# A change to a kernel

A Trainium2 kernel in raw Bass. Each change is traced through the code before it is run; then its result is given, and at the end why.

## The inputs

From the reference program:

~~~python
D_MODEL = 1024
BATCH = 1
SEQ = 512
DEPTH = 2
HEAD_DIM = 64
N_HEADS = D_MODEL // HEAD_DIM
N_MIXERS = 4
GROUP_HEADS = N_HEADS // N_MIXERS
GROUP_WIDTH = GROUP_HEADS * HEAD_DIM
D_FF = 4 * D_MODEL
NORM_EPS = 1e-6
Q_BLOCK = 128
NEG_INF = -1e30
FORCE = 1e30
TINY = 1e-30
N_BUCKETS = 32
MAX_DISTANCE = 128
N_BIAS_HEADS = 3 * GROUP_HEADS
MOBA_BLOCK = 256
MOBA_TOPK = 3
MOBA_Q_CHUNK = 64
NSA_KV_DIM = HEAD_DIM
CMP_LEN = 32
CMP_STRIDE = 16
CMP_HIDDEN = 256
SLC_LEN = 64
SLC_TOPN = 4
WINDOW = 512
DIFF_HALF = HEAD_DIM // 2
SPLIT_SIZES = ((GROUP_WIDTH,) * 3
               + (GROUP_WIDTH,) * 3
               + (GROUP_WIDTH,)
               + (NSA_KV_DIM,) * 6
               + (3 * GROUP_HEADS,)
               + (GROUP_WIDTH,) * 3)
D_IN = sum(SPLIT_SIZES)
D_FF_2 = 2816
D_POOL = 256
POOL_WINDOWS = (2, 4, 8, 16)
POOL_GROUP = D_POOL // len(POOL_WINDOWS)
D_CONV = 256
CONV_WIDTH = 3
NA_HEADS = 8
NA_HEAD_DIM = 64
D_NA = NA_HEADS * NA_HEAD_DIM
def setup_inputs(seed=0):
    out = dict(first_inputs(seed))
    for name, value in second_inputs(seed + 1).items():
        if name != "x":
            out[name + "_2"] = value
    return out
def setup_inputs(seed=0):
    import zlib
    import numpy as np
    out = dict(_drawn_inputs(seed))
    spreads = {}
    factors = {'cmp_pos_k': 23.094,
     'cmp_pos_v': 3.044,
     'diff_lambda': 15.2,
     'pool_scale_2': 3.249,
     'rpb_2': 64.0}
    for name, (base, spread) in spreads.items():
        noise = np.random.default_rng([zlib.crc32(name.encode()), seed]).standard_normal(out[name].shape)
        drawn = base * np.exp(spread * noise) if base else spread * noise
        out[name] = jnp.asarray(drawn.astype(out[name].dtype))
    for name, factor in factors.items():
        out[name] = (out[name] * factor).astype(out[name].dtype)
    return out
~~~

## The kernel

This version passes the check below. Parts that the changes do not touch are left out, as marked.

~~~python
import math
from collections import namedtuple
from contextlib import ExitStack
import numpy as np
import concourse.bass as bass
from concourse import mybir
ALU = mybir.AluOpType
ACT = mybir.ActivationFunctionType
AX = mybir.AxisListType
F32 = mybir.dt.float32
F32R = mybir.dt.float32r
P = 128
# ... lines 13 to 20 left out
PAIRS = HEADS // 2
# ... lines 22 to 106 left out
UNITS = [Unit("nsa", pair, pair, t, branch) for pair in range(PAIRS) for t in range(NT) for branch in range(2)]
UNITS += [Unit("stick", 2 + pair, pair, t, 0) for pair in range(PAIRS) for t in range(NT)]
UNITS += [Unit("diff", 4 + pair, pair, t, hh) for pair in range(PAIRS) for hh in range(2) for t in range(NT)]
UNITS += [Unit("moba", 6 + pair, pair, t, 0) for pair in range(PAIRS) for t in range(NT)]
N_UNITS = len(UNITS)
N_STEPS = N_UNITS + 3
STAGES_A = 8
FIRST = [min(u for u, x in enumerate(UNITS) if x.stage == stage) for stage in range(STAGES_A)]
LAST = [max(u for u, x in enumerate(UNITS) if x.stage == stage) for stage in range(STAGES_A)]
CHUNK = [4, 5, 0, 1, 6, 7, 2, 3]
STICKS = range(FIRST[2], LAST[3] + 1)
RING = 4
def ring_slot(u):
    if u < STICKS.start:
        return u % RING
    if u in STICKS:
        return 1 + (u - STICKS.start) % (RING - 1)
    return (0, 3, 1, 2)[(u - STICKS.stop) % RING]
SLOT_OF = [ring_slot(u) for u in range(N_UNITS)]
HELD_BY = [max([v for v in range(u) if SLOT_OF[v] == SLOT_OF[u]], default=None) for u in range(N_UNITS)]
LOGITS_HELD = max(u for u in range(STICKS.start) if SLOT_OF[u] == 0)
# ... lines 128 to 140 left out
MAPS1 = NORMS1 = TRS1 = 2 * N_UNITS
def columns(**widths):
    at, out = 0, {}
# ... lines 144 to 152 left out
def emit(nc, x_in, weights, const_in, bucket_in, par1_in, par2_in, table_in, rpb_in, out):
    with ExitStack() as ctx:
        def sb(name, shape, dtype=F32):
            return ctx.enter_context(nc.sbuf_tensor(name, shape, dtype))
        def sem(name):
            return ctx.enter_context(nc.semaphore(name))
# ... lines 159 to 203 left out
        ring = cut(2 * RING * SEQ).rearrange("p (b s) -> p b s", b=2 * RING)
        score, prob = ring[:, 0:2, :], ring[:, 2:2 * RING, :]
# ... lines 206 to 233 left out
        def logits_of(u):
            return logits[(u - FIRST[2]) % 2]
# ... lines 236 to 239 left out
        def tiles_of(unit):
            return (unit.t + 1) * P
# ... lines 242 to 268 left out
        h1v = sb("h1v", [P, 2, HEADS, CMP_PAD])
        vc_diag = sb("vc_diag", [P, GROUP])
        cmp_bias = sb("cmp_bias", [P, NT, HEADS, CMP_PAD])
        cmp_mask = sb("cmp_mask", [P, NT, HEADS, CMP_PAD])
        pc = sb("pc", [P, NT, HEADS, CMP_PAD])
        pcg = sb("pcg", [P, NT, HEADS, CMP_PAD])
        beats = score[:, 0, :].rearrange("p (b n) -> p b n", b=2)
        centre_row = sb("centre_row", [1, SEQ], F32R)
        ones_row = sb("ones_row", [1, P], F32R)
        tab33 = sb("tab33", [N_BUCKETS + 1, 12])
        def bank(name):
            return ctx.enter_context(nc.psum_tensor(name, [P, SEQ], F32))
        acc = [bank("acc0"), bank("acc1")]
        scp = [bank("score0"), bank("score1")]
        trp = [bank("trans0"), bank("trans1")]
        outp, spare = bank("outp"), bank("spare")
        w_loaded = [sem(f"w_loaded{s}") for s in range(SLOTS)]
        pieces_done = sem("pieces_done")
        evacuated = [sem("evacuated0"), sem("evacuated1")]
        const_rest = sem("const_rest")
        const_loaded, x_loaded, table_loaded = sem("const_loaded"), sem("x_loaded"), sem("table_loaded")
        par_loaded, rpb_loaded = sem("par_loaded"), sem("rpb_loaded")
        split_done, high_done = sem("split_done"), sem("high_done")
        op_raw, op_hi, op_lo = sem("op_raw"), sem("op_hi"), sem("op_lo")
        last_squared = sem("last_squared")
        centre_summed, centre_ready, centre_out, first_centred = (
            sem("centre_summed"), sem("centre_ready"), sem("centre_out"), sem("first_centred"))
        squares_added, ln_total, mean_squared, var_ready = (
            sem("squares_added"), sem("ln_total"), sem("mean_squared"), sem("var_ready"))
        hid_ready, relu_ready = sem("hid_ready"), sem("relu_ready")
        bias_stored = sem("bias_stored")
        rows_stored, t5_loaded, stored = sem("rows_stored"), sem("t5_loaded"), sem("stored")
        pe_end, act_end, dve_end, pool_end = sem("pe_end"), sem("act_end"), sem("dve_end"), sem("pool_end")
        x_turned, vec_ready, vec_copied, tab_set, zeroed = (sem("x_turned"), sem("vec_ready"), sem("vec_copied"),
                                                            sem("tab_set"), sem("zeroed"))
        scaled_hi, scaled_lo, out_done = sem("scaled_hi"), sem("scaled_lo"), sem("out_done")
        squared, summed, rstd_ready = sem("squared"), sem("summed"), sem("rstd_ready")
        chunk_squared, square_added = sem("chunk_squared"), sem("square_added")
        stat_ready, ln_stat_ready = sem("stat_ready"), sem("ln_stat_ready")
        ln_summed, ln_squared, ln_var, ln_rstd, ln_scaled = (
            sem("ln_summed"), sem("ln_squared"), sem("ln_var"), sem("ln_rstd"), sem("ln_scaled"))
        lam_dots, lam_exps = sem("lam_dots"), sem("lam_exps")
        v_ready = sem("v_ready")
        v_turned, v_copied = sem("v_turned"), sem("v_copied")
        bias_loaded = [None if a is None else sem(f"bias_loaded{n}") for n, a in enumerate(stage_bias)]
        bias_ready = sem("bias_ready")
# ... lines 315 to 321 stand in the diff
        ns_turned, ns_keys, blocks_ready, hid_sq, hid_poly, hid_exp, gelu_ready = (
            sem("ns_turned"), sem("ns_keys"), sem("blocks_ready"), sem("hid_sq"),
            sem("hid_poly"), sem("hid_exp"), sem("gelu_ready"))
        cmp_kv, cmp_copied, cmp_scores, cmp_shift, cmp_exp, pc_ready, pc_turned, pc_copied, imp_ready = (
            sem("cmp_kv"), sem("cmp_copied"), sem("cmp_scores"), sem("cmp_shift"), sem("cmp_exp"),
            sem("pc_ready"), sem("pc_turned"), sem("pc_copied"), sem("imp_ready"))
        gate_exp = sem("gate_exp")
        silu_ready = sem("silu_ready")
        pooled, pool_mm = sem("pooled"), sem("pool_mm")
        pair_read = sem("pair_read")
        out_turned, out_copied = sem("out_turned"), sem("out_copied")
        def big_pad(n, wide):
            return big[:, n * wide:(n + 1) * wide]
        block = ctx.enter_context(nc.Block())
        def settle(eng, *waits):
            waits = [(s, eng.compute_val(value)) for s, value in waits]
            eng.wait_ge(const_loaded, 16)
            for s, value in waits:
                eng.wait_ge(s, value)
        def begin(eng, stage):
            settle(eng, *[(end, stage) for end in (pe_end, act_end, dve_end, pool_end)])
        def finish(eng, end):
            eng.drain().then_inc(end, 1)
        @block.sync
        def _(sp):
            first = CONST["neg_rows"][1]
            sp.dma_start(const[:, 0:first], const_in[:, 0:first]).then_inc(const_loaded, 16)
            sp.dma_start(space[:, 0:2 * NT, :].rearrange("p (t h) s -> p t (h s)", t=NT),
                         x_in.rearrange("(t p) d -> p t d", p=P)).then_inc(x_loaded, 16)
            def piece(offset, width, slot, split):
                if split is not None:
                    sp.wait_ge(split_done, split)
                sp.dma_start(wraw[:, slot, 0:width], bass.AP(weights.tensor, offset, [[width, P], [1, width]])
                             ).then_inc(w_loaded[slot], 16)
            size = P * PIECE
            for s in range(SLOTS):
                piece(s * size, PIECE, s, None)
            sp.dma_start(const[:, first:], const_in[:, first:]).then_inc(const_rest, 16)
            with sp.Fori(1, DEPTH * ROUNDS1) as r:
                for s in range(SLOTS):
                    piece(r * (SLOTS * size) + s * size, PIECE, s, r * SLOTS + s - SLOTS + 1)
            ffn = []
            for n, r_gu in zip(PARTS2, R_GU):
                ffn += [(r_gu, PIECE), (R_DOWN, n * P)]
            runs = ffn + [(NA_PIECES // SLOTS + R_OUT, PIECE)] + ffn
            layer_size = sum(k * SLOTS * P * w for k, w in runs)
# ... lines 368 to 380 left out
        def _(pe):
# ... lines 382 to 438 left out
            def norm(n, rnd):
                keep_warm(rnd, 12)
                settle(pe, (stat_ready, n))
# ... lines 442 to 444 left out
            def layer_norm(m, rnd):
                keep_warm(rnd, 8)
                settle(pe, (ln_total, m * 2 + 1))
                pe.matmul(scp[0][:, :], ones, stat, start=True, stop=True).then_inc(ln_summed, 1)
                settle(pe, (ln_total, m * 2 + 2))
# ... lines 450 to 465 left out
            def attention(layer):
# ... lines 467 to 526 left out
                settle(pe, (hid_out, layer + 1))
# ... lines 528 to 570 left out
                def scores(u):
                    x = UNITS[u]
                    width = tiles_of(x)
# ... lines 574 to 590 left out
                def turn(u):
                    x = UNITS[u]
# ... lines 593 to 596 left out
                    for b in range(1 if x.kind == "diff" else 2):
                        pe.wait_ge(normed, at + (2 * u + 2 if x.kind == "diff" else 2 * u + b + 1))
                        for j in range(x.t + 1):
                            mm = pe.transpose(trp[b][:, j * P:(j + 1) * P],
                                              ring[:, 2 * SLOT_OF[u] + b, j * P:(j + 1) * P], ident)
                        mm.then_inc(transposed, 2 if x.kind == "diff" else 1)
                def values(u):
                    x = UNITS[u]
                    if u == FIRST[x.stage]:
                        if x.kind != "nsa":
                            pe.wait_ge(v_copied, layer * 6 + (x.stage - 1))
                        if x.stage > 0:
                            pe.wait_ge(stage_read, layer * STAGES_A + x.stage)
# ... lines 610 to 651 left out
                for i in range(N_STEPS):
                    if i < N_UNITS:
# ... lines 654 to 657 left out
                    elif halves > 0:
# ... lines 659 to 665 left out
                    if 2 <= i < N_UNITS + 2:
# ... lines 667 to 699 left out
            def neighbourhood(layer):
# ... lines 701 to 716 left out
                def turn(u):
                    n = NA_TILES[u % NT][1]
                    for hh in range(2):
                        pe.wait_ge(normed, nb + (2 * u + hh + 1))
# ... lines 721 to 760 left out
                for i in range(2):
                    settle(pe, (pooled, layer * 2 + i + 1))
# ... lines 763 to 804 left out
            with pe.Fori(0, DEPTH) as layer:
# ... lines 806 to 809 left out
                settle(pe, (stat_ready, layer * 2 + 1))
# ... lines 811 to 847 left out
        def _(act):
# ... lines 849 to 864 left out
            def centred_squares(m, gp):
                act.wait_ge(centre_summed, m + 1)
                copy(centre_row[:, :], scp[0][0:1, :], -1.0 / P).then_inc(centre_ready, 1)
                for k in range(NC):
                    if k < 2:
                        act.wait_ge(first_centred, m + 1)
                    else:
                        settle(act, (evacuated[k % 2], gp + (k // 2 + 1)), (squares_added, m * (NC - 1) + (k - 1)))
# ... lines 873 to 893 left out
            def attention(layer):
                at = layer * MAPS1
                done = layer * (ROUNDS1 * SLOTS)
                def high_for(n):
                    slot = n % SLOTS
                    settle(act, (w_loaded[slot], layer * (ROUNDS1 * 16) + (n // SLOTS * 16 + 32)),
                           (pieces_done, done + (n + 1)))
                    copy(wH[:, slot, :], wraw[:, slot, :]).then_inc(high_done, 1)
                def out_of(name):
# ... lines 903 to 907 left out
                    elif name[0] in "qk":
# ... lines 909 to 912 left out
                    elif name[0] == "p":
# ... lines 914 to 979 left out
                act.wait_ge(pc_turned, layer * 2 + 2)
                copy(pcT, trp[0][:, :]).then_inc(pc_copied, 1)
                out_of("q2")
                high_for(A_AT["q2"])
                load_stage_bias(1)
                def exponential(u):
                    x, pb = UNITS[u], 2 * SLOT_OF[u]
                    width = tiles_of(x)
                    if x.kind == "stick":
                        act.wait_ge(transposed, at + 2 * (HELD_BY[u] + 1))
                        act.wait_ge(biased, at + (2 * u + 2))
                        t = ring[:, pb:pb + 2, 0:width]
                        act.activation(t, logits_of(u)[:, :, 0:width], ACT.Abs)
                        act.drain()
                        act.activation(t, t, ACT.Exp, scale=-1.0)
                        act.drain()
                        act.activation(t, t, ACT.Ln, bias=one_col).then_inc(exped, 2)
                        return
                    for b in range(2):
                        m = (2 * u + b) % STATS
                        act.wait_ge(biased, at + (2 * u + b + 1))
                        a = ring[:, pb + b, 0:width]
                        act.activation(a, a, ACT.Exp, bias=negmax[:, m:m + 1], scale=-1.0,
                                       accum_out=denom[:, m:m + 1]
                                       ).then_inc(exped, 1)
                def stick_weights(u):
                    x, pb = UNITS[u], 2 * SLOT_OF[u]
                    t = ring[:, pb:pb + 2, 0:tiles_of(x)]
                    act.wait_ge(sb_arg, layer * (PAIRS * NT) + (u - FIRST[2] + 1))
                    act.activation(t, t, ACT.Exp).then_inc(normed, 2)
                def turned_out(u):
                    x = UNITS[u]
                    width = tiles_of(x)
                    if u >= 1:
                        act.wait_ge(pv_done, at + 2 * u)
                    for b in range(1 if x.kind == "diff" else 2):
                        act.wait_ge(transposed, at + (2 * u + 2 if x.kind == "diff" else 2 * u + b + 1))
                        copy(probT[:, b, 0:width], trp[b][:, 0:width]).then_inc(pt_ready, 2 if x.kind == "diff" else 1)
                def mix_high(n):
                    k = MIX_ORDER[n]
                    if n == 0:
                        act.wait_ge(pieces_done, done + R_ATT * SLOTS)
                    if k in (6, 7):
                        act.wait_ge(df_done, layer * PAIRS + (k - 5))
                    else:
                        act.wait_ge(stage_read, layer * STAGES_A + (CHUNK.index(k) + 1))
                    copy(opH[:, k, :], mixT[:, k, :]).then_inc(mix_hi, 1)
# ... lines 1027 to 1036 stand in the diff
                            high_for(A_AT[name])
                    for core in range(2, 6):
                        if i == PIECE_STEP.get(f"v{core}", -2) + 3:
                            values_by_key(core)
                    for stage, step in ((4, 17), (5, 25), (6, 33), (7, 41)):
                        if i == step:
                            load_stage_bias(stage)
                    if i == 4:
                        act.wait_ge(lam_dots, layer + 1)
                        act.activation(lam2, lam_tmp, ACT.Exp).then_inc(lam_exps, 1)
                    for pair in range(PAIRS):
                        if i == LAST[4 + pair] + 4:
                            act.wait_ge(stage_read, layer * STAGES_A + (5 + pair))
                            act.activation(rows[:, 0, :], mixT[:, 6 + pair, :], ACT.Square).then_inc(df_sq, 1)
                        if i == LAST[4 + pair] + 6:
                            act.wait_ge(df_sum, layer * PAIRS + pair + 1)
                            power(rows[:, 1, :], spare[:, :], 1.0 / HEAD, lam_eps, df_rstd)
                    for n, step in enumerate(HIGH_STEP):
                        if i == step:
                            mix_high(n)
                    for y, step in enumerate(HALF_STEP):
                        if i == step + 1 and closes_piece(y):
                            high_for(R_ATT * SLOTS + half_from(y) // NC)
                mix_high(NC - 1)
                for y, step in enumerate(HALF_STEP):
                    if step + 1 >= N_STEPS and closes_piece(y):
                        high_for(R_ATT * SLOTS + half_from(y) // NC)
                gps = layer * GPS1 + (GP_SETUP + 12 + NC // 2)
                for k in range(NC):
                    settle(act, (evacuated[k % 2], gps + (k // 2 + 1)))
                    act.activation(scaledH[:, k, :], xT[:, k, :], ACT.Copy, scale=p1("norm_mlp")[:, k:k + 1]
                                   ).then_inc(scaled_hi, 1)
                    if k >= 3:
                        settle(act, (square_added, layer * (NC - 1) + (k - 2)))
                    act.activation(stat if k == 0 else chunk_squares[:, k % 2, :], xT[:, k, :], ACT.Square
                                   ).then_inc(chunk_squared, 1)
                    if (k + 1) * OUT_B // NC > k * OUT_B // NC:
                        high_for(R_ATT * SLOTS + OUT_A + k * OUT_B // NC)
                finish(act, act_end)
            def neighbourhood(layer):
                mb = layer * (2 * NA_UNITS) + DEPTH * MAPS1
                tb = layer * (2 * NA_UNITS) + DEPTH * TRS1
                def out_of(n):
                    name = NA_ORDER[n]
                    act.wait_ge(pieces_done, layer * (ROUNDS2 * SLOTS) + ((ROUND_B2 + ROUND_NA) * SLOTS + n + 1))
                    q, kk, _ = na_qkv(int(name[1]))
# ... lines 1083 to 1087 left out
                    elif name[0] == "k":
                        copy(kk.rearrange("p (c r) -> p r c", r=GRID_H), by_row).then_inc(done, 1)
                    elif name[0] == "v":
# ... lines 1091 to 1097 left out
                def exponential(u):
                    width = NA_KEYS[u % NT]
                    for hh in range(2):
# ... lines 1101 to 1104 left out
                        act.activation(prob[:, m % 4, 0:width], score[:, hh, 0:width], ACT.Exp,
                                       bias=negmax[:, m % STATS:m % STATS + 1], scale=-1.0,
                                       accum_out=denom[:, m % STATS:m % STATS + 1]).then_inc(exped, 1)
                def turned_out(u):
                    width = NA_KEYS[u % NT]
                    for hh in range(2):
                        if u >= 1:
                            act.wait_ge(pv_done, tb + (2 * u))
                        act.wait_ge(transposed, tb + (2 * u + hh + 1))
                        copy(probT[:, hh, 0:width], trp[hh][:, 0:width]).then_inc(pt_ready, 1)
                out_of(0)
                out_of(1)
                for i in range(NA_STEPS):
# ... lines 1118 to 1123 left out
                    if 1 <= i <= NA_UNITS:
                        turned_out(i - 1)
# ... lines 1126 to 1131 left out
            def ffn(stage, rounds, count, m, at, which):
                def gate(r, j, src):
                    settle(act, (pieces_done, r * SLOTS + rounds * SLOTS + 2 * j + 1),
# ... lines 1135 to 1179 left out
            with act.Fori(0, DEPTH) as layer:
# ... lines 1181 to 1188 left out
                with act.Fori(0, PARTS1) as part:
                    gps = layer * GPS1 + part * GP_PART1 + (GP_SETUP + GP_MLP)
                    for j in range(PART):
                        settle(act, (evacuated[j % 2], gps + (j // 2 + 1)))
                        act.activation(hidH[:, j, :], evac[:, j % 2, :], ACT.Square).then_inc(relu_ready, 1)
                settle(act, (evacuated[1], layer * GPS1 + (GPS1 + GP_SETUP)))
# ... lines 1195 to 1230 left out
        def _(dve):
# ... lines 1232 to 1240 left out
            def low_parts(src, n):
                for k in range(NC):
                    settle(dve, (op_hi, n * NC + k + 1))
# ... lines 1244 to 1251 left out
            def add_centred(rounds, m, scale):
                for d in range(NC):
                    add_tile(rounds, d // SLOTS, d % SLOTS, scale)
                    if d == 2:
                        dve.drain()
                        dve.wait_ge(centre_out, m + 1)
                        for k in range(2):
                            ins = dve.tensor_tensor(xT[:, k, :], scp[1][:, :], xT[:, k, :], ALU.add)
# ... lines 1260 to 1264 left out
                    if d == 2:
                        dve.wait_ge(ln_squared, m * NC + 2)
                        dve.tensor_tensor(square_sum, chunk_squares[:, 0, :], chunk_squares[:, 1, :], ALU.add
# ... lines 1268 to 1272 left out
                dve.tensor_tensor(stat, stat, xT[:, NC - 1, :], ALU.add).then_inc(ln_total, 1)
                add_square(m, NC - 1, ln_total)
            def add_square(m, k, done=None):
                dve.drain()
                dve.wait_ge(ln_squared, m * NC + (k + 1))
                dve.tensor_tensor(square_sum, square_sum, chunk_squares[:, k % 2, :], ALU.add
                                  ).then_inc(done or squares_added, 1)
            def layer_norm(m, which, at):
                gains = [p2("ln_g")[:, which * NC + k:which * NC + k + 1] for k in range(NC)]
                biases = [p2("ln_b")[:, which * NC + k:which * NC + k + 1] for k in range(NC)]
                def centre(k):
                    dve.scalar_tensor_tensor(xT[:, k, :], scp[0][:, :], -1.0 / D_MODEL, xT[:, k, :], ALU.mult, ALU.add)
# ... lines 1285 to 1301 left out
                for k in range(NC):
                    settle(dve, (op_hi, at * NC + k + 1))
                    dve.scalar_tensor_tensor(opL[:, k, :], xT[:, k, :], biases[k], opH[:, k, :].bitcast(F32),
                                             ALU.add, ALU.subtract).then_inc(op_lo, 1)
# ... lines 1306 to 1310 left out
            def attention(layer):
# ... lines 1312 to 1318 left out
                def build_blocks():
                    settle(dve, (evacuated[0], gp + 1))
                    src = side[:, 0, :]
                    dve.tensor_tensor(blocks[:, :, 0:N_CMP],
                                      bass.AP(src.tensor, src.offset, [list(src.ap[0]), [1, CMP_LEN], [CMP_STRIDE, N_CMP]]),
                                      p1("pos").unsqueeze(2).to_broadcast([P, CMP_LEN, N_CMP]), ALU.add)
# ... lines 1325 to 1336 left out
                def compressed_bias():
                    settle(dve, (t5_loaded, layer * 16 + 16))
# ... lines 1339 to 1352 left out
                dve.tensor_scalar(gates, gates, 1.0, None, ALU.add)
# ... lines 1354 to 1362 left out
                dve.tensor_scalar(g, g, 0.044715, 1.0, ALU.mult, ALU.add)
# ... lines 1364 to 1366 left out
                dve.tensor_scalar(g, g, 1.0, None, ALU.add)
# ... lines 1368 to 1383 left out
                dve.tensor_tensor(flat(pcg), trp[0][:, :].rearrange("p (a n) -> p a n", n=CMP_PAD)[:, :, 0:N_CMP],
                                  flat(cmp_bias), ALU.add)
# ... lines 1386 to 1388 left out
                dve.tensor_tensor(flat(pcg), flat(pcg), spread(cmax), ALU.subtract).then_inc(cmp_shift, 1)
                split_for(A_AT["k1"])
                dve.wait_ge(cmp_exp, layer + 1)
                dve.tensor_tensor(flat(pc), flat(pc), flat(cmp_mask), ALU.mult)
                dve.drain()
                dve.tensor_reduce(csum, flat(pc), AX.X, ALU.add)
                dve.drain()
                dve.tensor_scalar(csum, csum, TINY, None, ALU.max)
                dve.drain()
                dve.reciprocal(csum, csum)
                dve.drain()
                dve.tensor_tensor(flat(pc), flat(pc), spread(csum), ALU.mult).then_inc(pc_ready, 1)
                dve.drain()
                dve.tensor_tensor(pcg[:, :, :, 0:N_CMP].rearrange("p t h n -> p (t h) n"), flat(pc),
                                  gates_of(0), ALU.mult).then_inc(pc_ready, 1)
                split_for(A_AT["v2"])
                dve.wait_ge(imp_ready, layer + 1)
                dve.tensor_tensor(imp, scp[0][:, 0:NT * N_SLC].rearrange("p (t j) -> p t j", t=NT),
                                  c("past").rearrange("p (t j) -> p t j", t=NT), ALU.mult)
                dve.drain()
                dve.tensor_tensor(imp, imp, c("force").rearrange("p (t j) -> p t j", t=NT), ALU.add)
                dve.drain()
                shape = [P, NT, N_SLC, N_SLC]
                mine, other = imp.unsqueeze(3).to_broadcast(shape), imp.unsqueeze(2).to_broadcast(shape)
                more = beats[:, 0, :].rearrange("p (t j i) -> p t j i", t=NT, j=N_SLC)
                same = beats[:, 1, :].rearrange("p (t j i) -> p t j i", t=NT, j=N_SLC)
                dve.tensor_tensor(more, other, mine, ALU.is_gt)
                dve.tensor_tensor(same, other, mine, ALU.is_equal)
                dve.drain()
                dve.tensor_tensor(beats[:, 1, :].rearrange("p (t j) -> p t j", t=NT),
                                  beats[:, 1, :].rearrange("p (t j) -> p t j", t=NT),
                                  c("earlier").unsqueeze(1).to_broadcast([P, NT, N_SLC * N_SLC]), ALU.mult)
                dve.drain()
                dve.tensor_tensor(beats[:, 0, :], beats[:, 0, :], beats[:, 1, :], ALU.add)
                dve.drain()
                dve.tensor_reduce(rank, more, AX.X, ALU.add)
                dve.drain()
                dve.tensor_scalar(sel_neg, rank, float(SLC_TOPN), NEG, ALU.is_ge, ALU.mult)
                dve.drain().then_inc(sel_done, 1)
                split_for(A_AT["q2"])
                def add_bias(u):
                    x = UNITS[u]
                    width = tiles_of(x)
                    for b in range(2):
                        m = (2 * u + b) % STATS
                        waits = [(scores_ready, at + (2 * u + b + 1))]
# ... lines 1435 to 1442 stand in the diff
                            continue
                        if x.kind == "nsa" and x.part == 0:
                            waits.append((sel_ready, layer * (2 * PAIRS * NT) + (2 * (x.pair * NT + x.t) + b + 1)))
                            bias = sel_bias[:, b, 0:width]
                        else:
# ... lines 1448 to 1453 stand in the diff
                        dve.tensor_tensor_reduce(ring[:, 2 * SLOT_OF[u] + b, 0:width], scp[b][:, 0:width], bias, -1.0, 3e38,
                                                 ALU.add, ALU.min, negmax[:, m:m + 1]).then_inc(biased, 1)
                def weigh(u):
                    x, pb = UNITS[u], 2 * SLOT_OF[u]
                    width = tiles_of(x)
                    dve.wait_ge(exped, at + (2 * u + 2))
                    if x.kind == "stick":
                        t = ring[:, pb:pb + 2, 0:width]
                        z = logits_of(u)[:, :, 0:width]
                        dve.scalar_tensor_tensor(t, z, 0.0, t, ALU.max, ALU.add)
                        dve.drain()
                        for hh in range(2):
# ... lines 1466 to 1474 stand in the diff
                    dve.tensor_scalar(denom[:, col], denom[:, col], TINY, None, ALU.max)
                    dve.drain()
                    dve.reciprocal(recip[:, col], denom[:, col])
                    dve.drain()
                    if x.kind == "nsa":
                        first = (1 + x.part) * HEADS + x.pair * 2
                        dve.tensor_tensor(recip[:, col], recip[:, col], gates[:, x.t, first:first + 2], ALU.mult)
                        dve.drain()
                    if x.kind == "diff":
                        dve.tensor_tensor(recip[:, col], recip[:, col], lam_pair, ALU.mult)
                        dve.drain()
                        one, two = ring[:, pb, 0:width], ring[:, pb + 1, 0:width]
                        dve.tensor_scalar(two, two, recip[:, m + 1:m + 2], None, ALU.mult)
                        dve.drain()
                        dve.scalar_tensor_tensor(one, one, recip[:, m:m + 1], two, ALU.mult, ALU.subtract
                                                 ).then_inc(normed, 2)
                        return
                    for b in range(2):
                        a = ring[:, pb + b, 0:width]
                        dve.tensor_scalar(a, a, recip[:, m + b:m + b + 1], None, ALU.mult).then_inc(normed, 1)
                def heads_of(stage):
                    dve.wait_ge(pv_done, at + 2 * (LAST[stage] + 1))
                    dve.tensor_scalar(mixT[:, CHUNK[stage], :], outp[:, :], 1.0, None, ALU.mult
                                      ).then_inc(stage_read, 1)
                def lam_products():
                    lv = p1("lam").rearrange("p (a b d) -> p a b d", a=2, b=2)
                    dve.tensor_tensor(lam_prod.rearrange("p (a d) -> p a d", a=2), lv[:, :, 0, :], lv[:, :, 1, :], ALU.mult)
                    dve.drain()
                    dve.tensor_reduce(lam_tmp, lam_prod.rearrange("p (a d) -> p a d", a=2), AX.X, ALU.add
                                      ).then_inc(lam_dots, 1)
                def lam_factors():
                    dve.wait_ge(lam_exps, layer + 1)
                    dve.scalar_tensor_tensor(lam_one, lam2[:, 0:1], p1("lam_init")[:, 0:1], lam2[:, 1:2], ALU.add,
                                             ALU.subtract)
                    dve.drain()
                    dve.scalar_tensor_tensor(lam_scale, lam_one, -1.0, lam_one, ALU.mult, ALU.max)
                    dve.drain()
                    dve.tensor_scalar(lam_scale, lam_scale, 1.0, None, ALU.max)
                    dve.drain()
                    dve.reciprocal(lam_scale, lam_scale)
                    dve.drain()
                    dve.tensor_tensor(lam_one, lam_one, lam_scale, ALU.mult)
                    dve.tensor_scalar(lam_eps, lam_scale, lam_scale, NORM_EPS, ALU.mult, ALU.mult)
                    dve.tensor_tensor(subln, p1("subln"), p1("lam_init")[:, 1:2], ALU.mult)
                def mix_low(n):
                    k = MIX_ORDER[n]
                    dve.wait_ge(mix_hi, layer * NC + (n + 1))
                    dve.tensor_tensor(opL[:, k, :], mixT[:, k, :], opH[:, k, :].bitcast(F32), ALU.subtract
                                      ).then_inc(mix_lo, 1)
                def add_group(group):
# ... lines 1525 to 1529 left out
                    dve.tensor_tensor(xT[:, d, :], acc[m % 2][:, :], xT[:, d, :], ALU.add).then_inc(evacuated[m % 2], 1)
                def scaled_low(k):
                    settle(dve, (scaled_hi, layer * NC + (k + 1)))
# ... lines 1533 to 1535 left out
                for i in range(N_STEPS):
                    if i < N_UNITS:
                        add_bias(i)
                    if 1 <= i <= N_UNITS:
# ... lines 1540 to 1582 left out
            def neighbourhood(layer):
# ... lines 1584 to 1591 left out
                def add_bias(u):
# ... lines 1593 to 1596 left out
                    for hh in range(2):
                        m = 2 * u + hh
                        waits = [(scores_ready, mb + (m + 1))]
                        if hh == 0:
                            waits.append((bias_ready, layer * (3 * NA_PAIRS) + (3 * pair + part + 1)))
                        if u >= 1:
                            waits.append((exped, mb + (m - 1)))
                        settle(dve, *waits)
                        to, src = (a.rearrange("p (k r) -> p k r", r=GRID_H)
                                   for a in (score[:, hh, 0:NA_KEYS[t]], scp[hh][:, 0:NA_KEYS[t]]))
                        dve.tensor_tensor_reduce(to, src, bias[:, hh, :, 0:n].rearrange("p r k -> p k r"), -1.0, 3e38,
                                                 ALU.add, ALU.min, negmax[:, m % STATS:m % STATS + 1]
                                                 ).then_inc(biased, 1)
                def normalise(u):
                    m = 2 * u
                    col = slice(m % STATS, m % STATS + 2)
                    dve.wait_ge(exped, mb + (m + 2))
# ... lines 1614 to 1617 left out
                    for hh in range(2):
                        a = prob[:, (m + hh) % 4, 0:NA_KEYS[u % NT]]
                        dve.tensor_scalar(a, a, recip[:, (m + hh) % STATS:(m + hh) % STATS + 1], None, ALU.mult
                                          ).then_inc(normed, 1)
# ... lines 1622 to 1626 left out
                def convolve(i):
# ... lines 1628 to 1638 left out
                    for k in (1, 2):
                        dve.scalar_tensor_tensor(y, z[:, k:k + SEQ], w[:, k:k + 1], y, ALU.mult, ALU.add)
# ... lines 1641 to 1658 left out
            def add_tile(rounds, r, j, scale):
# ... lines 1660 to 1662 left out
                if scale is None:
                    ins = dve.tensor_tensor(x, acc[j % 2][:, :], x, ALU.add)
                else:
                    ins = dve.scalar_tensor_tensor(x, x, scale, acc[j % 2][:, :], ALU.mult, ALU.add)
# ... lines 1667 to 1726 left out
            with dve.Fori(0, DEPTH) as layer:
# ... lines 1728 to 1733 left out
                with dve.Fori(0, PARTS1) as part:
                    rounds = layer * ROUNDS1 + part * R_PART1 + ROUND_MLP
                    tiles = layer * (PARTS1 * PART) + part * PART
                    for j in range(PART):
                        waits = [(pieces_done, rounds * SLOTS + (j + 1)), (rstd_ready, layer * 2 + 2)]
                        if j >= 2:
                            waits.append((relu_ready, tiles + (j - 1)))
                        settle(dve, *waits)
# ... lines 1742 to 1770 left out
        def _(pool):
            def add_squares(layer, gp):
                for k in range(NC - 1):
                    settle(pool, (evacuated[k % 2], gp + (k // 2 + 1)))
# ... lines 1775 to 1778 left out
                    if k > 0:
                        pool.tensor_tensor(stat, stat, to, ALU.add)
                settle(pool, (last_squared, layer + 1))
                pool.drain()
                pool.tensor_tensor(stat, stat, last_square, ALU.add)
                pool.drain().then_inc(stat_ready, 1)
            def add_centred(stage, m, gp):
                begin(pool, stage)
                settle(pool, (first_centred, m + 1))
                pool.tensor_tensor(stat, xT[:, 0, :], xT[:, 1, :], ALU.add)
                for k in range(2, NC - 1):
                    settle(pool, (evacuated[k % 2], gp + (k // 2 + 1)))
                    pool.drain()
                    pool.tensor_tensor(stat, stat, xT[:, k, :], ALU.add)
                pool.drain().then_inc(ln_stat_ready, 1)
                finish(pool, pool_end)
            def window_means(i):
                border = max(POOL_WINDOWS)
                wide = SEQ + 2 * border
                space4 = mixT[:, 0:4, :].rearrange("p i s -> p (i s)")
                pads = [space4[:, n * wide:(n + 1) * wide] for n in range(3)]
                for pad in pads:
                    pool.memset(pad, 0.0)
                pool.drain()
                pool.tensor_copy(pads[0][:, border:border + SEQ], side[:, i, :])
                pool.drain()
                at, done = 0, 0
                for w in POOL_WINDOWS[0:2 * i + 2]:
                    lo, hi = (1, 0) if w == 2 else (w // 4, w // 4)
                    to = 1 if at != 1 else 2
                    span = slice(border // 2, wide - border // 2)
                    pool.tensor_tensor(pads[to][:, span], pads[at][:, span.start - lo:span.stop - lo],
                                       pads[at][:, span.start + hi:span.stop + hi], ALU.add)
                    pool.drain()
                    at = to
                    if w in POOL_WINDOWS[2 * i:2 * i + 2]:
                        g = slice(HEAD * done, HEAD * (done + 1))
                        pool.tensor_tensor(pcT[g], pads[at][g, border:border + SEQ],
                                           c("inv_count")[g, i * SEQ:(i + 1) * SEQ], ALU.mult)
                        pool.drain()
                        pool.tensor_tensor(side[g, i, :], pcT[g], side[g, i, :], ALU.subtract)
                        done += 1
                pool.drain().then_inc(pooled, 1)
            finish(pool, pool_end)
            with pool.Fori(0, DEPTH) as layer:
                stage = layer * STAGES1 + 1
                begin(pool, stage + ST_ATT)
                settle(pool, (rstd_ready, layer * 2 + 1))
                pool.memset(blkL[:, :, :].bitcast(F32), 0.0).then_inc(low_cleared, 1)
                at = layer * MAPS1
                settle(pool, (sel_done, layer + 1))
                for u, x in enumerate(UNITS):
                    if x.kind != "nsa" or x.part == 1:
                        continue
                    width = tiles_of(x)
                    for hh in range(2):
                        waits = []
                        if u == FIRST[x.stage] and hh == 0:
                            waits.append((bias_loaded[x.stage], layer * 16 + 16))
                        if u >= 2:
                            waits.append((biased, at + (2 * (u - 2) + hh + 1)))
                        settle(pool, *waits)
                        pool.tensor_tensor(
                            sel_bias[:, hh, 0:width].rearrange("p (j k) -> p j k", k=SLC_LEN),
# ... lines 1843 to 1848 stand in the diff
                    pool.tensor_tensor(stat, stat, chunk_squares[:, k % 2, :], ALU.add).then_inc(square_added, 1)
                    pool.drain()
                pool.drain().then_inc(stat_ready, 1)
                finish(pool, pool_end)
                begin(pool, stage + ST_MLP)
                add_squares(layer, gps + (GPS1 - NC // 2))
                finish(pool, pool_end)
            finish(pool, pool_end)
            with pool.Fori(0, DEPTH) as layer:
                stage = layer * STAGES2 + ST_B2
                gps = layer * GPS2 + GP_B2
                add_centred(stage + ST_FFN1, layer * 3, gps + (GP_FFN - NC // 2))
                begin(pool, stage + ST_NA)
                settle(pool, (rpb_loaded, layer * 16 + 16))
                mb = layer * (2 * NA_UNITS) + DEPTH * MAPS1
                gp = layer * GPS2 + (GP_B2 + GP_NA)
                for pair in range(NA_PAIRS):
                    for to, cols, mask, last in ((first_bias, slice(NA_COLS, NA_REACH), "mask_first", 0),
                                                 (inner_bias, slice(0, NA_REACH), "mask_inner", 2),
                                                 (last_bias, slice(0, NA_EDGE), "mask_last", 3)):
                        if pair > 0:
                            pool.wait_ge(biased, mb + 2 * ((pair - 1) * NT + last + 1))
                        for hh in range(2):
                            rel = rpb_raw[:, pair * 2 + hh]
                            pool.tensor_tensor(to[:, hh], rel[:, :, cols],
                                               c(mask).unsqueeze(1).to_broadcast(list(to[:, hh].shape)), ALU.add)
                        pool.drain().then_inc(bias_ready, 1)
                    if pair >= 2:
                        n = NA_AT[f"s{pair - 2}"]
                        settle(pool, (evacuated[n % 2], gp + (n // 2 + 1)))
                        window_means(pair - 2)
                finish(pool, pool_end)
                add_centred(stage + ST_OUT2, layer * 3 + 1, gps + GP_OUT2)
                add_centred(stage + ST_FFN2, layer * 3 + 2, gps + (GPS2 - NC // 2))
def _bucket(n):
    exact = N_BUCKETS // 2
    nf = np.maximum(n, 1).astype(np.float32)
    large = exact + (np.log(nf / np.float32(exact)) / np.float32(math.log(MAX_DISTANCE / exact))
                     * np.float32(N_BUCKETS - exact)).astype(np.int32)
    return np.where(n < exact, n, np.minimum(large, N_BUCKETS - 1))
def _constants():
    a = np.zeros((P, CONST_W), np.float32)
    def put(name, v):
        lo, hi = CONST[name]
        a[:v.shape[0], lo:hi] = v.reshape(v.shape[0], -1)
    p, m = np.arange(P)[:, None], np.arange(SEQ)[None]
# ... lines 1895 to 1923 left out
def _pieces(inputs):
    out = []
    def put(w):
        k = w.shape[0] // P
        out.append(w.reshape(k, P, P).transpose(1, 0, 2).reshape(-1))
    g = inputs
    sizes = (GROUP,) * 7 + (HEAD,) * 6 + (3 * HEADS,) + (GROUP,) * 3
    at = np.concatenate([[0], np.cumsum(sizes)]).tolist()
    for l in range(DEPTH):
# ... lines 1933 to 1940 left out
        for name in A_ORDER:
            n = int(name[-1]) if name[-1].isdigit() else 0
            if name[0] == "C":
                out.append(both[:, n * per:(n + 1) * per].reshape(-1))
            elif name[0] == "p":
                put(cols(6, n))
            elif name in ("c", "s", "w"):
                put(cols(7 + 2 * "csw".index(name), 0))
            elif name == "g":
# ... lines 1950 to 1954 left out
        for order in (MIX_ORDER[0:OUT_A], MIX_ORDER[OUT_A:]):
            tiles = [w_out[k * P:(k + 1) * P, d * P:(d + 1) * P] for d in range(NC) for k in order]
            for n in range(0, len(tiles), NC):
                out.append(np.stack(tiles[n:n + NC], 1).reshape(-1))
# ... lines 1959 to 1983 left out
    out.append(np.zeros(SLOTS * P * PIECE, np.float32))
# ... lines 1985 to 2010 left out
        at = (RPB_PAD - 1 + (np.arange(NA_HEADS) * RPB_H * RPB_W)[None, :, None, None]
              + ((GRID_H - 1 - row)[:, None, None, None] + np.arange(GRID_H)[None, None, :, None]) * RPB_W
              - col[:, None, None, None] + np.arange(NA_REACH)[None, None, None, :])
# ... lines 2014 to 2042 left out
~~~

## The check

Each version is built for the chip and then run in the instruction-level simulator with its race detector on. The run must end, and the outputs must be finite and agree with the reference within bounds. A version can fail by a data race, a semaphore race, a deadlock, NaN or inf, wrong values, a read of memory that it has not written, or a refusal by the build. The simulator fills memory that was never written with NaN and refuses most reads of bytes that still belong to an earlier tile. The race detector takes semaphore waits and drains, with what follows from them, as order. Queue order serves between TensorE's matmuls and transposes, except in the row-tile case below; on another engine it does not order a compute instruction's write after an earlier compute instruction's read, whatever the distance. It also counts as data races, when nothing orders them, two engines on one PSUM bank and 32-partition quadrant, reads included; two matmuls from different row tiles of one tiling mode into one bank and quadrant; and two Pool instructions in which different Q7 cores both read or both write the same 16 partitions, the cores being counted from each operand's start partition. A wait on an engine's compute instruction covers its earlier compute instructions. Most reads of SBUF or PSUM bytes last written under another tensor's name are refused, padding included.

## Change 1, to the kernel above

~~~diff
--- before.py
+++ after.py
@@ -315,7 +315,7 @@
         scores_ready, biased, exped, normed = sem("scores_ready"), sem("biased"), sem("exped"), sem("normed")
         sel_done, sel_ready = sem("sel_done"), sem("sel_ready")
         transposed, pt_ready, pv_done = sem("transposed"), sem("pt_ready"), sem("pv_done")
-        sb_arg, stage_read = sem("sb_arg"), sem("stage_read")
+        sb_sums, sb_arg, stage_read = sem("sb_sums"), sem("sb_arg"), sem("stage_read")
         df_sq, df_sum, df_rstd, df_done = sem("df_sq"), sem("df_sum"), sem("df_rstd"), sem("df_done")
         mix_hi, mix_lo = sem("mix_hi"), sem("mix_lo")
         hid_out, hid_turned, low_cleared = sem("hid_out"), sem("hid_turned"), sem("low_cleared")
@@ -1027,10 +1027,10 @@
                 for i in range(N_STEPS):
                     if i < N_UNITS:
                         exponential(i)
+                    if 2 <= i < N_UNITS + 2:
+                        turned_out(i - 2)
                     if 1 <= i <= N_UNITS and UNITS[i - 1].kind == "stick":
                         stick_weights(i - 1)
-                    if 2 <= i < N_UNITS + 2:
-                        turned_out(i - 2)
                     for name in STREAM:
                         if i == PIECE_STEP[name] + 1:
                             out_of(name)
@@ -1435,8 +1435,8 @@
                         if x.kind == "stick":
                             if u == STICKS.start:
                                 waits.append((transposed, at + 2 * (LOGITS_HELD + 1)))
-                            else:
-                                waits.append((exped, at + (2 * u - 2)))
+                            elif u >= STICKS.start + 2:
+                                waits.append((sb_arg, layer * len(STICKS) + (u - STICKS.start - 1)))
                             settle(dve, *waits)
                             dve.tensor_tensor(logits_of(u)[:, b, 0:width], scp[b][:, 0:width],
                                               c("strict")[:, SEQ - width:SEQ], ALU.add).then_inc(biased, 1)
@@ -1448,6 +1448,8 @@
                             bias = t5_cols(stage_bias[x.stage], x.part if x.kind == "diff" else b, x.t)
                             if u == FIRST[x.stage] or x.kind == "nsa" and u == FIRST[x.stage] + 1:
                                 waits.append((bias_loaded[x.stage], layer * 16 + 16))
+                        if u == STICKS.stop:
+                            waits.append((sb_arg, layer * len(STICKS) + len(STICKS)))
                         if HELD_BY[u] is not None:
                             waits.append((transposed, at + 2 * (HELD_BY[u] + 1)))
                         settle(dve, *waits)
@@ -1466,9 +1468,7 @@
                             a = ring[:, pb + hh, 0:width]
                             dve.tensor_tensor_scan(a[:, ::-1], one_row[:, 0:width], a[:, ::-1], 0.0,
                                                    ALU.mult, ALU.subtract)
-                        dve.drain()
-                        dve.tensor_tensor(t, t, z, ALU.add).then_inc(sb_arg, 1)
-                        dve.drain()
+                        dve.drain().then_inc(sb_sums, 1)
                         return
                     m = (2 * u) % STATS
                     col = slice(m, m + 2)
@@ -1843,6 +1843,10 @@
                             stage_bias[x.stage][:, hh, SEQ - width:SEQ].rearrange("p (j k) -> p j k", k=SLC_LEN),
                             sel_neg[:, x.t, 0:width // SLC_LEN].unsqueeze(2).to_broadcast([P, width // SLC_LEN, SLC_LEN]),
                             ALU.add).then_inc(sel_ready, 1)
+                for u in STICKS:
+                    t = ring[:, 2 * SLOT_OF[u]:2 * SLOT_OF[u] + 2, 0:tiles_of(UNITS[u])]
+                    settle(pool, (sb_sums, layer * len(STICKS) + (u - STICKS.start + 1)))
+                    pool.tensor_tensor(t, t, logits_of(u)[:, :, 0:tiles_of(UNITS[u])], ALU.add).then_inc(sb_arg, 1)
                 gps = layer * GPS1 + GP_SETUP
                 for k in range(1, NC):
                     settle(pool, (chunk_squared, layer * NC + (k + 1)))
~~~

### Trace

1. The diff, hunk by hunk.
 a. Semaphore names: `sb_sums` is added beside `sb_arg` and `stage_read`.
 b. ACT step loop: `turned_out(i - 2)` moves before `stick_weights(i - 1)`. Touched: `probT`, `trp`, ring slots.
 c. DVE `add_bias`, stick branch: the `exped` wait for every stick unit after the first becomes an `sb_arg` wait from the third stick unit on. Touched: `logits`.
 d. DVE `add_bias`, common branch: at `u == STICKS.stop` a wait on `sb_arg` for `len(STICKS)` counts is added.
 e. DVE `weigh`: the add of `z` into `t` and the drain after it go; the drain before it now increments `sb_sums`.
 f. Pool: a new loop over `STICKS` waits on `sb_sums`, adds `logits_of(u)` into the ring slot and increments `sb_arg`.

2. Numbers. `GROUP_HEADS` is 4, so there are 2 pairs, and 512/128 gives `NT` 4. `UNITS` holds nsa 0..15, stick 16..23, diff 24..39 and moba 40..47. `STICKS` is `range(16, 24)`, of length 8, with stop 24. Ring slots: 16→1, 17→2, 18→3, 19→1, 20→2, 21→3, 22→1, 23→2; then 24→0, 25→3, 26→1, 27→2. `LOGITS_HELD` is 12. The logits alternate: even stick units use `logits[0]`, odd ones `logits[1]`.

3. Hunk a, f: counts. Per layer `sb_sums` gets one increment per stick unit, 8 in all, and the Pool waits for `layer * 8 + (u - 15)`: 1 for unit 16, 5 for unit 20, 8 for unit 23. `sb_arg` gets one per unit, and `stick_weights` waits on `layer * (PAIRS * NT) + (u - FIRST[2] + 1)`, also 1..8. The two formulas agree, since `PAIRS * NT` is 8. Only Pool increments `sb_arg` now, in program order. The counts match.

4. Hunk f: operands. The Pool reads and writes F32 SBUF: `t` is ring data written by DVE scans, and `z` is `logits_of(u)` written by `add_bias(u)`. No PSUM operand appears. Does the drain before `sb_sums` cover the scans? `dve.drain().then_inc(sb_sums, 1)` follows both scans, and the Trainium skill's page "PSUM — Partial Sum Buffer" says a drain waits for the engine to go idle, so its increment is a true completion signal. Every add starts at partition 0 in all operands, so each Q7 core stays on its own 16 partitions.

5. Hunk f: Pool order. Before the stick loop, Pool runs the eight nsa part-0 units, whose last is 14 and whose `biased` wait is for unit 12. Could this starve? DVE reaches units 12 and 14 with no dependence on `sb_arg`, so the Pool gets to unit 16 freely.

6. Hunk b: ACT order. At i = 18: `exponential(18)`, `turned_out(16)`, `stick_weights(17)`. `turned_out(16)` needs `transposed` of 16, which needs `normed` of 16, given by `stick_weights(16)` at i = 17. That is earlier on ACT. At i = 19, `exponential(19)` waits for `transposed` of `HELD_BY[19]` = 16, again produced from step 17's exponential. The PE call order is left out in part, but none of these requires an ACT instruction later in the queue. No cycle is seen on ACT.

7. Hunk c: reuse of logits. For u = 18 the wait is `sb_arg >= 1`, i.e. unit 16, the previous user of `logits[0]`. For u = 20 it is 3, unit 18; for u = 23 it is 6, unit 21. `sb_arg` of a unit follows `sb_sums`, which follows `exped`, so the ACT `Abs` read is covered also. For u = 17 the removed wait was `exped` for unit 15. Its buffer `logits[1]` is defined in left-out lines; the ring's four slots are otherwise assigned, and within the printed use nobody reads that buffer under that name earlier in the layer. Nothing printed makes this a race.
 Progress: `add_bias(18)` at step 18 needs `sb_sums` of 16, from `weigh(16)`, due at step 17. With `add_bias(i)` first and the weighing guarded by `1 <= i <= N_UNITS`, unit i−1 is weighed at step i. Thus a distance of two units is satisfiable: `add_bias(23)` needs unit 21, weighed at step 22.

8. Hunk d: does the same distance hold at u = 24? The lines are:
 `if u == STICKS.stop:`
 `waits.append((sb_arg, layer * len(STICKS) + len(STICKS)))`
 In layer 0 that is `sb_arg >= 8`. Unit 24 is a diff unit, so it takes this branch, at b = 0 already. Eight counts include the Pool add of unit 23, which waits `sb_sums >= 8`, and the eighth increment of `sb_sums` sits at the end of `weigh(23)`.
 The DVE loop reads `if i < N_UNITS:` / `add_bias(i)`, then `if 1 <= i <= N_UNITS:`. The body line under it is left out, but the range i = 1..48 is exactly that of unit i−1 for all 48 units, so `weigh(23)` runs at i = 24, after `add_bias(24)`.

9. Can anything else meet the wait? At the time DVE reaches `add_bias(24)`, it has weighed units 16..22: `sb_sums` is 7, Pool has done 7 adds and `sb_arg` is 7. Pool stands at `sb_sums >= 8`. DVE stands at `sb_arg >= 8` with `weigh(23)` behind it in its own in-order queue. ACT has finished `exponential(23)` and blocks in `stick_weights(23)` on `sb_arg >= 8`. No other engine increments either semaphore. A one-unit distance, unlike step 7's two, makes a cycle DVE → Pool → DVE. Slot 0, which unit 24 overwrites, was last used as logits by unit 22 if `logits[0]` is that slot, so a count of 7 would speak of it; the code asks for 8.

10. Hunk e neighbours: the dropped trailing drain leaves the next DVE work on another unit, with `settle` waits and the drain before `sb_sums` in front of it. Closed by those waits and that drain.

11. Weighing. Units 16 to 23 look sound in counts and in ordering. The wait in `add_bias(24)` cannot be met on any schedule, as its count depends on a DVE instruction queued behind it. It is met in the first layer, before any output is made. The only unseen line, the call under `1 <= i <= N_UNITS`, has its index fixed by its guard. The forecast is a hang.

Verdict before the run: it deadlocks (chance of passing: 4 in 100).

### Result

The version deadlocked.

~~~text
DeadlockException: Deadlock detected!
simulate(): machine quiescent with 12 timeline(s) still parked — deadlock:
  Core 0: DVE waits for PL, PL waits for DVE.
  The program has branches, so an instruction said to be still to come may never run.
  Core 0: DVE is stuck at I-11448 (EventSemaphore, just before kernel.py:1456): sb_arg (Sem179) is 7 and must be >= 8. PL I-14938 (TensorTensor, kernel.py:1849) adds 1 on each pass of its loop, and PL is stuck in that loop at I-14973; 7 more instructions would add to it.
  Core 0: PL is stuck at I-14973 (TensorTensor, kernel.py:1849): sb_sums (Sem178) is 7 and must be >= 8. DVE I-11317 (Drain, just before kernel.py:1441) adds 1 on each pass of its loop, and DVE is stuck in that loop at I-11448; 7 more instructions would add to it.
  Core 0: SP is stuck at I-15349 (FusedRegOps, just before kernel.py:354): split_done (Sem113) is 31 and must be >= 32. DVE I-10722 (TensorTensor, kernel.py:1317) adds 1 on each pass of its loop, and DVE is stuck in that loop at I-11448; 143 more instructions would add to it.
  Core 0: PE is stuck at I-2264 (Matmult, kernel.py:589): biased (Sem1
~~~

## Trying a fix

Steps 8 and 9 found it: the message's `sb_arg` 7 against 8 is DVE in `add_bias(24)`, its `sb_sums` 7 against 8 the Pool at unit 23. The repair must cover unit 22, likely slot 0's last logits user, hence seven; the base version already overwrote slot 0 before `weigh(23)`.

~~~diff
--- before.py
+++ after.py
@@ -1450,5 +1450,5 @@
                                 waits.append((bias_loaded[x.stage], layer * 16 + 16))
                         if u == STICKS.stop:
-                            waits.append((sb_arg, layer * len(STICKS) + len(STICKS)))
+                            waits.append((sb_arg, layer * len(STICKS) + len(STICKS) - 1))
                         if HELD_BY[u] is not None:
                             waits.append((transposed, at + 2 * (HELD_BY[u] + 1)))
~~~

`weigh(22)` precedes `add_bias(24)` on DVE, and the message shows seven counts already reached, so the wait can pass and `weigh(23)` can release the Pool. The eighth increment follows that wait through `sb_sums`, so it cannot race it. The remaining risk is `logits[1]`: its storage is in left-out lines, and the Pool's late read for unit 23 might meet an early reuse there. The printed code shows none, so a pass is likely. Chance of passing: 84 in 100.

The patched version failed with a semaphore race.

~~~text
SemaphoreRace: PE (I-2284) waits for semaphore $172 normed >= 47, which can be met by Activation (I-8985) (incremented it to 48) and also by DVE (I-11489) (incremented it to 50): on hardware the wait may pass after either.
~~~

### A second try, on top of the first

The first cause held: the deadlock is gone, and a race it hid shows. The PE wait is `turn(23)` at b = 0, 2·23+0+1 = 47. Activation's 48 is `stick_weights(23)`, which adds 2; DVE's 50 is `weigh(24)`. `weigh(24)` waits for `exped` 50, from `exponential(24)`, which precedes `stick_weights(23)` on ACT, so the two increments are unordered. Before hunk b, `turned_out(22)` followed `stick_weights(23)`. Hunk b cut that. The repair must order DVE's first later increment after ACT's last: a wait for `normed` 2·24 = 48 in `weigh(24)` does so and keeps the new ACT order. At the entry, `stick_weights(16)` already follows `weigh(15)` through `sb_sums` and `sb_arg`.

~~~diff
--- before.py
+++ after.py
@@ -1460,4 +1460,6 @@
                     width = tiles_of(x)
                     dve.wait_ge(exped, at + (2 * u + 2))
+                    if u == STICKS.stop:
+                        dve.wait_ge(normed, at + 2 * u)
                     if x.kind == "stick":
                         t = ring[:, pb:pb + 2, 0:width]
~~~

DVE's increment to 50 now follows the increment to 48 that PE counts, so the race closes. `stick_weights(23)` needs only the Pool's eighth add, released by `weigh(23)` one step earlier on DVE, so no cycle is visible. The new wait also puts later DVE work behind the Pool's last add. What remains is another ordering lost by hunk b or a reuse of `logits[1]` in left-out lines. Chance of passing: 85 in 100.

The patched version passed the check.

The run confirms both waits together; the patched version was not run on a chip. The patch cures the cycle and the race, and puts `weigh(24)` and the DVE work behind it after ACT's last stick unit. The second try's "must" is too strict: an order of DVE's increment after PE's waits in `turn(23)` would also have closed the race. That `logits[0]` is slot 0 is a guess at left-out lines. "needs only the Pool's eighth add" is false: `stick_weights(23)` also stands behind `exponential(24)` and `turned_out(22)` on ACT.

## Why change 1 failed

A wait can be met only if the work behind its last count is not queued behind the wait itself. Before the change DVE made the add of `z` itself, so its own program order with the drain after the add stood where `sb_arg` stands now, and `add_bias(24)` had no wait on `sb_arg`.

The second rule concerns a semaphore with two incrementing engines. An increment that a wait did not count is safe if it is ordered after the wait, or after the increments that the wait counted. ACT increments `normed` for stick units and DVE for the others, and in the first patched version the first DVE increment after unit 23 was ordered after neither. The wait for `normed` in `weigh(24)` supplies the second of those orders. What closed the race before the change is not in the printed lines.

A chip would hang too on the version with change 1. The missing increments cannot be reached on any schedule, and the Trainium skill's page "Debugging Trainium Hangs" names an unsatisfiable set of semaphore waits as a cause of hangs.

The trace in hindsight. The forecast was right. Step 8 decided it by placing `weigh(23)` after `add_bias(24)`, and step 9 gave the values 7 and 7.

Step 9 is false where it says ACT "blocks in `stick_weights(23)` on `sb_arg >= 8`". At i = 24 ACT calls `exponential(24)` first, which waits for `biased` at 49 in layer 0, while units 0 to 23 give only 48. ACT stops there. The cycle between DVE and Pool does not depend on this.

Step 7's remark on unit 17 and `logits[1]`, and step 9's conditional about slot 0, rest on the left-out definition of `logits`. The patched version leaves unit 17 without the removed wait and passed, so the check found no fault there.

Step 11 finds units 16 to 23 sound in ordering, but the trace did not examine the `normed` increments where unit 23 meets unit 24. The first try's run showed that race once the hang was gone, and its forecast had not foreseen it.

To carry over. When an operation moves from an in-order engine to another engine, and the first engine waits for its result, check that the last increment needed comes from work queued ahead of that wait in the software-pipelined loop, above all at the boundary between two kinds of unit. Where two engines increment one semaphore, check their order at that boundary too.
